# A change to a kernel

A Trainium2 kernel in Tile for eight cores. Each change is traced through the code before it is run; then its result is given, and at the end why.

## The inputs

From the reference program:

~~~python
D_MODEL = 1024
BATCH = 1
SEQ = 256
DEPTH = 1
EPS = 1e-5
NEG_INF = -1e30
A_HEADS = 8
A_HEAD_DIM = 64
A_WIDTH = A_HEADS * A_HEAD_DIM
A_PATTERNS = ((128, 1), (512, 4), (2048, 16))
A_QBLOCK = 64
B_HEADS = 8
B_NOPE = 64
B_ROPE = 32
B_V = 64
B_WIDTH = B_HEADS * B_V
Q_LORA = 256
KV_LORA = 128
ROPE_THETA = 10000.0
B_QBLOCK = 128
OFF_QA = 0
OFF_KA = OFF_QA + A_WIDTH
OFF_VA = OFF_KA + A_WIDTH
OFF_CQ = OFF_VA + A_WIDTH
OFF_CKV = OFF_CQ + Q_LORA
OFF_KR = OFF_CKV + KV_LORA
OFF_GA = OFF_KR + B_ROPE
OFF_GB = OFF_GA + D_MODEL
IN_COLS = OFF_GB + D_MODEL
N_EXPERTS = 32
TOP_K = 4
D_EXPERT = D_MODEL
SWIGLU_LIMIT = 7.0
SWIGLU_ALPHA = 1.702
MOE_BLOCK = 256
kernel_name = "hybrid_dilated_mla_moe_encoder"
_drawn_inputs = setup_float32
def setup_float32(seed: int = 0) -> dict:
    key = jax.random.key(0)
    ks = jax.random.split(key, 20)
    n = jax.random.normal
    f = jnp.float32
    return {
        "x": n(ks[0], (BATCH, SEQ, D_MODEL), f),
        "norm1_g": 1.0 + 0.02 * n(ks[1], (DEPTH, D_MODEL), f),
        "w_in": n(ks[2], (DEPTH, D_MODEL, IN_COLS), f) * D_MODEL ** -0.5,
        "q_a_norm_g": 1.0 + 0.02 * n(ks[3], (DEPTH, Q_LORA), f),
        "kv_a_norm_g": 1.0 + 0.02 * n(ks[4], (DEPTH, KV_LORA), f),
        "w_uq": n(ks[5], (DEPTH, Q_LORA, B_HEADS, B_NOPE + B_ROPE), f) * Q_LORA ** -0.5,
        "w_uk": n(ks[6], (DEPTH, KV_LORA, B_HEADS, B_NOPE), f) * KV_LORA ** -0.5,
        "w_uv": n(ks[7], (DEPTH, KV_LORA, B_HEADS, B_V), f) * KV_LORA ** -0.5,
        "w_a_out": n(ks[8], (DEPTH, A_WIDTH, D_MODEL), f) * A_WIDTH ** -0.5,
        "w_b_out": n(ks[9], (DEPTH, B_WIDTH, D_MODEL), f) * B_WIDTH ** -0.5,
        "w_o": n(ks[10], (DEPTH, D_MODEL, D_MODEL), f) * D_MODEL ** -0.5,
        "norm2_g": 1.0 + 0.02 * n(ks[11], (DEPTH, D_MODEL), f),
        "w_router": n(ks[12], (DEPTH, D_MODEL, N_EXPERTS), f) * D_MODEL ** -0.5,
        "b_router": 0.01 * n(ks[13], (DEPTH, N_EXPERTS), f),
        "w_gate_up": n(ks[14], (DEPTH, N_EXPERTS, D_MODEL, 2 * D_EXPERT), f) * D_MODEL ** -0.5,
        "b_gate_up": 0.02 * n(ks[15], (DEPTH, N_EXPERTS, 2 * D_EXPERT), f),
        "w_down": n(ks[16], (DEPTH, N_EXPERTS, D_EXPERT, D_MODEL), f) * D_EXPERT ** -0.5,
        "b_down": 0.02 * n(ks[17], (DEPTH, N_EXPERTS, D_MODEL), f),
        "final_g": 1.0 + 0.02 * n(ks[18], (D_MODEL,), f),
    }
def setup_float32(seed=0):
    import zlib
    import numpy as np
    out = dict(_drawn_inputs(seed))
    spreads = {}
    factors = {'q_a_norm_g': 8.0,
     'kv_a_norm_g': 5.21,
     'b_gate_up': 5.153,
     'b_down': 24.136,
     'final_g': 24.584,
     'norm2_g': 3.252,
     'b_router': 4.075}
    for name, (base, spread) in spreads.items():
        noise = np.random.default_rng([zlib.crc32(name.encode()), seed]).standard_normal(out[name].shape)
        drawn = base * np.exp(spread * noise) if base else spread * noise
        out[name] = __import__('jax').numpy.asarray(drawn.astype(out[name].dtype))
    for name, factor in factors.items():
        out[name] = (out[name] * factor).astype(out[name].dtype)
    return out
def setup_inputs():
    return {k: jnp.asarray(v).astype(jnp.bfloat16) for k, v in setup_float32(0).items()}
~~~

## The kernel

This version passes the check below.

~~~python
import numpy as np
import ml_dtypes
import concourse.bass as bass
from concourse import mybir
BF = mybir.dt.bfloat16
F32 = mybir.dt.float32
ALU = mybir.AluOpType
ACTF = mybir.ActivationFunctionType
AX = mybir.AxisListType
G = [list(range(8))]
EPS = 1e-5
CAP = 64
NA = 12
NB = 6
HOLD = (5, 7, 9)
WARM = (4, 10, 12)
OFF_CQ, OFF_GA, OFF_GB = 1536, 1952, 2976
S8 = ("core_a", "core_b", "hbm")
def input_shard_spec():
    return {
        "w_uq": (None, None, S8, None),
        "w_uk": (None, None, S8, None),
        "w_uv": (None, None, S8, None),
        "w_a_out": (None, None, S8),
        "w_b_out": (None, None, S8),
        "w_o": (None, None, S8),
        "w_router": (None, S8, None),
        "w_gate_up": (None, S8, None, None),
        "b_gate_up": (None, S8, None),
        "w_down": (None, S8, None, None),
        "b_down": (None, S8, None),
    }
def _consts():
    p = np.arange(128)
    i = np.arange(256)
    upper = (p[:, None] <= p[None, :]).astype(np.float64)
    ones = np.ones((128, 128))
    iota1 = np.broadcast_to(np.arange(1, CAP + 1), (128, CAP))
    d = np.abs(i[:, None] - i[None, :])
    cnt = (d <= 64).astype(int) + (d % 4 == 0) + (d % 16 == 0)
    cmul = cnt.reshape(2, 128, 256).transpose(1, 0, 2).reshape(128, 512)
    wide = np.zeros((128, 196))
    wide[p, 67 + 4 * (p % 16)] = 1
    cb = np.concatenate([upper, ones, iota1, wide, cmul], axis=1)
    core = []
    for c in range(8):
        slope = 2.0 ** (-(c + 1.0))
        bias = np.where(cnt > 0, -8.0 * slope * d, -8e30)
        bias = bias.reshape(2, 128, 256).transpose(1, 0, 2).reshape(128, 512)
        oh = np.zeros((128, 8))
        oh[:, c] = 1
        core.append(np.concatenate([bias, oh], axis=1))
    pair = (p[:, None] // 4 == p[None, :] // 4).astype(np.float64)
    inv = 10000.0 ** (-np.arange(0, 32, 2, dtype=np.float64) / 32)
    ang = inv[:, None] * i[None, :]
    cs = np.concatenate([np.tile(np.cos(ang), (2, 1)), np.tile(np.sin(ang), (2, 1))], axis=1)
    return (
        cb.astype(ml_dtypes.bfloat16),
        np.stack(core).astype(ml_dtypes.bfloat16),
        pair.astype(np.float32),
        cs.astype(np.float32),
    )
def kernel(tc, ins, outs):
    nc = tc.nc
    out = outs[0]
    cb_np, core_np, pair_np, cs_np = _consts()
    cb_d = nc.inline_tensor(cb_np, name="cb_const")
    core_d = nc.inline_tensor(core_np, name="core_const")
    pair_d = nc.inline_tensor(pair_np, name="pair_const")
    cs_d = nc.inline_tensor(cs_np, name="cs_const")
    pid = nc.sync.partition_id()
    from contextlib import ExitStack
    st = ExitStack()
    with st:
        pool = st.enter_context(tc.sbuf_pool(name="keep", bufs=1))
        wpool = st.enter_context(tc.sbuf_pool(name="wts", bufs=NA))
        pp_ = tc.psum_pool(name="ps", bufs=8)
        psum = pp_.__enter__()
        fp = tc.sbuf_pool(name="front", bufs=1)
        front = fp.__enter__()
        def ps(shape, dt=F32, name="pst"):
            return psum.tile(shape, dt, name=name, tag="ps")
        x = ins["x"][0]
        w_in = ins["w_in"][0]
        xs = front.tile([128, 2, 1024], BF, name="xs")
        for t in range(2):
            nc.sync.dma_start(out=xs[:, t, :], in_=x[t * 128:(t + 1) * 128, :])
        vr = front.tile([19, 128], BF, name="vr")
        for o, n, v in ((0, 8, ins["norm1_g"][0]), (8, 8, ins["norm2_g"][0]), (16, 2, ins["q_a_norm_g"][0]), (18, 1, ins["kv_a_norm_g"][0])):
            nc.scalar.dma_start(out=vr[o:o + n, :], in_=v.rearrange("(k p) -> k p", p=128))
        identf = front.tile([128, 128], F32, name="identf")
        nc.gpsimd.memset(identf[:], 1.0)
        nc.gpsimd.affine_select(out=identf[:], in_=identf[:], compare_op=ALU.is_equal, fill=0.0, base=0, pattern=[[-1, 128]], channel_multiplier=1)
        identt = pool.tile([128, 128], BF, name="identt")
        nc.gpsimd.tensor_copy(identt[:], identf[:])
        ident = identt[:]
        onesf = front.tile([128, 128], F32, name="onesf")
        mhalf = pool.tile([128, 4], F32, name="mhalf")
        wrm = pool.tile([128, 512], BF, name="wrm")
        wqk = front.tile([128, 8, 2, 96], BF, name="wqk")
        for j in range(2):
            nc.sync.dma_start(out=wqk[:, :, j, 0:64], in_=w_in[:, bass.ds(pid * 64 + 512 * j, 64)].rearrange("(k p) c -> p k c", p=128))
        nc.scalar.dma_start(out=wqk[:, :, 0, 64:96], in_=w_in[:, OFF_CQ + 384:OFF_CQ + 416].rearrange("(k p) c -> p k c", p=128))
        wl = front.tile([128, 8, 384], BF, name="wl")
        nc.sync.dma_start(out=wl[:], in_=w_in[:, OFF_CQ:OFF_CQ + 384].rearrange("(k p) c -> p k c", p=128))
        core = pool.tile([128, 520], BF, name="core")
        nc.sync.dma_start(out=core[:], in_=core_d[bass.ds(pid, 1), :, :].rearrange("o p c -> (o p) c"))
        abias = core[:, 0:512].rearrange("p (t j) -> p t j", t=2)
        onehot = core[:, 512:520]
        csn = front.tile([128, 512], F32, name="csn")
        nc.sync.dma_start(out=csn[64:96, :], in_=cs_d[:, :])
        cb = pool.tile([128, cb_np.shape[1]], BF, name="cb")
        nc.sync.dma_start(out=cb[:], in_=cb_d[:, :])
        upper = cb[:, 0:128]
        ones = cb[:, 128:256]
        iota1 = cb[:, 256:256 + CAP]
        wide = cb[:, 320:516]
        cmul = cb[:, 516:1028].rearrange("p (t j) -> p t j", t=2)
        wuq = front.tile([128, 2, 96], BF, name="wuq")
        nc.sync.dma_start(out=wuq[:], in_=ins["w_uq"][0].rearrange("(k p) h e -> p k (h e)", p=128))
        wuk = front.tile([128, 64], BF, name="wuk")
        nc.sync.dma_start(out=wuk[:], in_=ins["w_uk"][0].rearrange("p h e -> p (h e)"))
        wuv = front.tile([128, 64], BF, name="wuv")
        nc.sync.dma_start(out=wuv[:], in_=ins["w_uv"][0].rearrange("p h e -> p (h e)"))
        wv = front.tile([128, 8, 64], BF, name="wv")
        nc.sync.dma_start(out=wv[:], in_=w_in[:, bass.ds(pid * 64 + 1024, 64)].rearrange("(k p) c -> p k c", p=128))
        wg = front.tile([128, 8, 2, 128], BF, name="wg")
        for j, off in enumerate((OFF_GA, OFF_GB)):
            nc.sync.dma_start(out=wg[:, :, j, :], in_=w_in[:, bass.ds(pid * 128 + off, 128)].rearrange("(k p) c -> p k c", p=128))
        wao = front.tile([128, 8, 128], BF, name="wao")
        nc.sync.dma_start(out=wao[0:64], in_=ins["w_a_out"][0].rearrange("(h e) c -> e h c", e=64))
        nc.sync.dma_start(out=wao[64:128], in_=ins["w_b_out"][0].rearrange("(h e) c -> e h c", e=64))
        xc = front.tile([128, 2, 128], BF, name="xc")
        nc.sync.dma_start(out=xc[:], in_=x[:, bass.ds(pid * 128, 128)].rearrange("(t p) c -> p t c", p=128))
        wo = front.tile([128, 8, 128], BF, name="wo")
        nc.sync.dma_start(out=wo[:], in_=ins["w_o"][0].rearrange("(k p) c -> p k c", p=128))
        g2c = front.tile([128, 1], BF, name="g2c")
        nc.sync.dma_start(out=g2c[:], in_=ins["norm2_g"][0, bass.ds(pid * 128, 128)].rearrange("(p o) -> p o", o=1))
        wr = front.tile([128, 32], BF, name="wr")
        nc.gpsimd.dma_start(out=wr[:], in_=ins["w_router"][0])
        brt = front.tile([128, 32], BF, name="brt")
        nc.gpsimd.dma_start(out=brt[:], in_=ins["b_router"][0:1, :].to_broadcast([128, 32]))
        bgr = front.tile([64, 128], BF, name="bgr")
        nc.gpsimd.dma_start(out=bgr[:], in_=ins["b_gate_up"][0].rearrange("e (k p) -> (e k) p", p=128))
        bdn = pool.tile([4, 1024], BF, name="bdn")
        nc.gpsimd.dma_start(out=bdn[:], in_=ins["b_down"][0])
        pair = pool.tile([128, 128], F32, name="pair")
        nc.gpsimd.dma_start(out=pair[:], in_=pair_d[:, :])
        fgr = front.tile([4, 256], BF, name="fgr")
        nc.gpsimd.dma_start(out=fgr[:], in_=ins["final_g"].rearrange("(q c) -> q c", q=4))
        prev = []
        chunks = {}
        def stream(wp, e, kind, idx, after=None):
            wt = wp.tile([128, 8, 512], BF, name="wt", tag="wt")
            if kind == "d":
                src = ins["w_down"][0, e, :, idx * 512:(idx + 1) * 512]
            else:
                off = (0 if kind == "g" else 1024) + idx * 512
                src = ins["w_gate_up"][0, e, :, off:off + 512]
            pieces = 4 if (e, kind, idx) == (3, "d", 1) else 1
            n = 8 // pieces
            for q in range(pieces):
                d = nc.sync.dma_start(out=wt[:, q * n:(q + 1) * n, :], in_=src[q * n * 128:(q + 1) * n * 128, :].rearrange("(k p) f -> p k f", p=128))
                if q:
                    prev.append(d)
                    continue
                link(d, after)
            chunks[(e, kind, idx)] = wt
        def link(d, after):
            if after is not None:
                tc.add_manual_dep(d.ins, after.ins.name, mybir.DependencyInfo(mybir.DependencyClass.Sync, mybir.DependencyReason.DATA), reason="exchange first")
            if len(prev) >= 2:
                tc.add_manual_dep(d.ins, prev[-2].ins.name, mybir.DependencyInfo(mybir.DependencyClass.Sync, mybir.DependencyReason.DATA), reason="stream depth")
            prev.append(d)
        order = [(e, k, i) for e in range(4) for (k, i) in (("g", 0), ("u", 0), ("g", 1), ("u", 1), ("d", 0), ("d", 1))]
        hold = {}
        for o in order[:HOLD[0]]:
            stream(wpool, *o)
        ET = mybir.EngineType
        man = tc.manual_schedule(engines={ET.PE, ET.DVE, ET.Activation})
        man.__enter__()
        nc.vector.memset(wrm[:], 0.0)
        nc.vector.memset(onesf[:], 1.0)
        nc.vector.memset(mhalf[:], -0.5)
        pw = ps([128, 512], name="pw")
        def warm(n, src=None):
            for _ in range(n):
                l = wrm[:, 0:128] if src is None else src
                nc.tensor.matmul(pw[:], l, wrm[:], start=True, stop=True)
        warm(7)
        ssq = front.tile([128, 2], F32, name="ssq")
        xj = front.tile([128, 2, 1024], BF, name="xj", tag="mt")
        hT32 = front.tile([128, 8, 256], F32, name="hT32", tag="t8")
        hT = front.tile([128, 2, 8, 256], BF, name="hT")
        e1 = front.tile([128, 2], F32, name="e1")
        rs1 = front.tile([128, 2], F32, name="rs1")
        pvc = ps([128, 19], BF, name="pvc")
        nc.tensor.transpose(pvc[:], vr[:], ident[0:19, 0:19])
        vc = pool.tile([128, 19], F32, name="vc")
        nc.vector.tensor_copy(vc[:], pvc[:])
        g2 = vc[:, 8:16]
        g1b = vc[:, 0:8].unsqueeze(2).to_broadcast([128, 8, 128])
        tk = [slice(0, 128), slice(128, 256)]
        for t in range(2):
            nc.scalar.activation(xj[:, t, :], xs[:, t, :], ACTF.Square, accum_out=ssq[:, t:t + 1])
        for t in range(2):
            pt = ps([128, 8, 128], BF, name="pt")
            for k in range(8):
                nc.tensor.transpose(pt[:, k, :], xs[:, t, k * 128:(k + 1) * 128], ident)
            nc.vector.tensor_tensor(hT32[:, :, tk[t]], pt[:], g1b, ALU.mult)
            nc.scalar.copy(hT[:, 0, :, tk[t]], hT32[:, :, tk[t]])
        warm(6)
        nc.vector.tensor_scalar(e1[:], ssq[:], 1.0 / 1024, EPS, ALU.mult, ALU.add)
        nc.gpsimd.tensor_tensor(rs1[:], e1[:], mhalf[:, 0:2], ALU.pow)
        for t in range(2):
            nc.vector.tensor_tensor(hT[:, 1, :, tk[t]], hT32[:, :, tk[t]], hT[:, 0, :, tk[t]], ALU.subtract)
        nc.vector.tensor_scalar(e1[:], e1[:], EPS, None, ALU.mult)
        grp = front.tile([128, 4, 2, 256], F32, name="grp", tag="t8")
        r1, r2, p0, p1 = (grp[:, i] for i in range(4))
        diag = front.tile([128, 2, 128], F32, name="diag")
        for t in range(2):
            nc.vector.tensor_scalar(diag[:, t, :], identf[:], rs1[:, t:t + 1], None, ALU.mult)
        nc.gpsimd.tensor_scalar(wqk[:, :, 1, 64:80], wqk[:, :, 0, 80:96], -1.0, None, ALU.mult)
        nc.gpsimd.tensor_copy(wqk[:, :, 1, 80:96], wqk[:, :, 0, 64:80])
        wuqs = front.tile([128, 2, 32], BF, name="wuqs")
        nc.gpsimd.tensor_scalar(wuqs[:, :, 0:16], wuq[:, :, 80:96], -1.0, None, ALU.mult)
        nc.gpsimd.tensor_copy(wuqs[:, :, 16:32], wuq[:, :, 64:80])
        def proj(dst, lhs, vs=(0, 1)):
            for v in vs:
                for k in range(8):
                    nc.tensor.matmul(dst, lhs(k), hT[:, v, k, :], start=(v == 0 and k == 0), stop=(v == 1 and k == 7))
        def split(dst, src):
            nc.scalar.copy(dst[0], src)
            nc.vector.tensor_tensor(dst[1], src, dst[0], ALU.subtract)
        pa = [ps([96, 256], name=f"pa{j}") for j in range(2)]
        plat = [ps([128, 256], name=f"plat{m}") for m in range(3)]
        for v in range(2):
            for j in range(2):
                proj(pa[j][:], lambda k: wqk[:, k, j, :], (v,))
        pR = ps([128, 256], name="pR")
        nc.tensor.matmul(pR[:], onesf[:], diag[:].rearrange("p t j -> p (t j)"), start=True, stop=True)
        R1 = front.tile([128, 256], F32, name="R1")
        nc.scalar.copy(R1[:], pR[:])
        R1b = R1[:].unsqueeze(1).to_broadcast([128, 2, 256])
        cs1 = front.tile([128, 2, 256], F32, name="cs1")
        csv = csn[64:96, :].rearrange("p (s n) -> p s n", s=2)
        nc.gpsimd.tensor_tensor(cs1[64:96], csv, R1[64:96].unsqueeze(1).to_broadcast([32, 2, 256]), ALU.mult)
        qka = front.tile([64, 2, 256], F32, name="qka")
        for j in range(2):
            nc.vector.tensor_tensor(qka[:, j, :], pa[j][0:64], R1[0:64], ALU.mult)
        sq = front.tile([128, 3, 256], F32, name="sq")
        cnh = [front.tile([128, 3, 256], BF, name=f"cnh{v}") for v in range(2)]
        rsl = front.tile([128, 2, 2], F32, name="rsl")
        diag2 = front.tile([128, 2, 128], F32, name="diag2")
        scq = front.tile([128, 2], F32, name="scq")
        R2 = front.tile([64, 256], F32, name="R2")
        qkb = front.tile([128, 2, 256], F32, name="qkb")
        vab = front.tile([128, 2, 2, 64], F32, name="vab")
        def lat(m):
            proj(plat[m][:], lambda k: wl[:, k, m * 128:(m + 1) * 128])
        def late_evac(m):
            gv = vc[:, 16 + m:17 + m]
            nc.scalar.activation(cnh[0][:, m, :], plat[m][:], ACTF.Copy, scale=gv)
            nc.vector.scalar_tensor_tensor(cnh[1][:, m, :], plat[m][:], gv, cnh[0][:, m, :], ALU.mult, ALU.subtract)
            nc.scalar.activation(sq[:, m, :], plat[m][:], ACTF.Square)
        def rowstat(w, ms):
            pst = ps([128, 2], name=f"pstat{w}")
            for t in range(2):
                for m in ms:
                    nc.tensor.matmul(pst[:, t:t + 1], sq[:, m, tk[t]], onesf[:, 0:1], start=(m == ms[0]), stop=(m == ms[-1]))
            return pst
        def rowscale(w, pst, width):
            nc.vector.scalar_tensor_tensor(rsl[:, w, :], pst[:], 1.0 / width, e1[:], ALU.mult, ALU.add)
            nc.gpsimd.tensor_tensor(rsl[:, w, :], rsl[:, w, :], mhalf[:, 0:2], ALU.pow)
        lat(2)
        late_evac(2)
        nc.vector.tensor_tensor(r1[64:96, 1], pa[0][64:96], cs1[64:96, 0], ALU.mult)
        nc.vector.tensor_tensor(r2[64:96, 1], pa[1][64:96], cs1[64:96, 1], ALU.mult)
        nc.gpsimd.tensor_tensor(qkb[64:96, 1], r1[64:96, 1], r2[64:96, 1], ALU.add)
        sa = [ps([128, 256], name=f"sa{t}") for t in range(2)]
        for t in range(2):
            nc.tensor.matmul(sa[t][:], qka[:, 0, tk[t]], qka[:, 1, :], start=True, stop=False)
            nc.tensor.matmul(sa[t][:], ident, abias[:, t, :], start=False, stop=True)
        st1 = rowstat(1, (2,))
        nm0 = front.tile([128, 2], F32, name="nm0")
        l0 = front.tile([128, 2], F32, name="l0")
        for t in range(2):
            nc.vector.tensor_reduce(nm0[:, t:t + 1], sa[t][:], AX.X, ALU.max, negate=True)
            nc.vector.tensor_scalar(nm0[:, t:t + 1], nm0[:, t:t + 1], 0.125, None, ALU.mult)
            nc.scalar.activation(p0[:, t, :], sa[t][:], ACTF.Exp, bias=nm0[:, t:t + 1], scale=0.125)
        rowscale(1, st1, 128)
        for t in range(2):
            nc.vector.scalar_tensor_tensor(p0[:, t, :], p0[:, t, :], 1.0, cmul[:, t, :], ALU.mult, ALU.mult, accum_out=l0[:, t:t + 1])
        lat(0)
        late_evac(0)
        for t in range(2):
            nc.vector.tensor_scalar(diag2[:, t, :], identf[:], rsl[:, 1, t:t + 1], None, ALU.mult)
        nc.vector.reciprocal(l0[:], l0[:])
        for t in range(2):
            nc.vector.tensor_scalar(p0[:, t, :], p0[:, t, :], l0[:, t:t + 1], None, ALU.mult)
        pkn = ps([64, 256], name="pkn")
        for v in range(2):
            nc.tensor.matmul(pkn[:], wuk[:], cnh[v][:, 2, :], start=(v == 0), stop=(v == 1))
        lat(1)
        late_evac(1)
        pR2 = ps([64, 256], name="pR2")
        nc.tensor.matmul(pR2[:], onesf[:, 0:64], diag2[:].rearrange("p t j -> p (t j)"), start=True, stop=True)
        nc.scalar.copy(R2[:], pR2[:])
        nc.vector.tensor_tensor(qkb[0:64, 1, :], pkn[:], R2[:], ALU.mult)
        po = ps([128, 256], name="po")
        def transp(which, p):
            pp = ps([128, 2, 256], F32, name="pp")
            pT = front.tile([128, 2, 256], F32, name=f"pT{which}", tag="pT")
            for t in range(2):
                for j in range(2):
                    nc.tensor.transpose(pp[:, j, tk[t]], p[:, t, j * 128:(j + 1) * 128], identf[:])
            nc.scalar.copy(pT[:], pp[:])
            return pT
        def weigh(which, pT):
            for j in range(2):
                nc.tensor.matmul(po[which * 64:which * 64 + 64, :], vab[:, which, j, :], pT[:, j, :], start=(j == 0), stop=(j == 1))
        pT0 = transp(0, p0)
        pqk = ps([128, 256], name="pqk")
        pqs = ps([128, 256], name="pqs")
        for n in range(4):
            v, k = divmod(n, 2)
            nc.tensor.matmul(pqs[64:96, :], wuqs[:, k, :], cnh[v][:, k, :], start=(n == 0), stop=(n == 3))
        for n in range(4):
            v, k = divmod(n, 2)
            nc.tensor.matmul(pqk[0:96, :], wuq[:, k, :], cnh[v][:, k, :], start=(n == 0), stop=(n == 3))
        nc.vector.tensor_tensor(r2[64:96, 0], pqs[64:96], csv[:, 1], ALU.mult)
        nc.scalar.copy(qkb[0:64, 0, :], pqk[0:64, :])
        nc.vector.tensor_tensor(r1[64:96, 0], pqk[64:96], csv[:, 0], ALU.mult)
        nc.vector.tensor_tensor(qkb[64:96, 0], r1[64:96, 0], r2[64:96, 0], ALU.add)
        st0 = rowstat(0, (0, 1))
        rowscale(0, st0, 256)
        nc.vector.tensor_scalar(scq[:], rsl[:, 0, :], 96.0 ** -0.5, None, ALU.mult)
        sb = [ps([128, 256], name=f"sb{t}") for t in range(2)]
        for t in range(2):
            nc.tensor.matmul(sb[t][:], qkb[0:96, 0, tk[t]], qkb[0:96, 1, :], start=True, stop=True)
        pv = [ps([128, 2, 64], name=f"pv{w}") for w in range(2)]
        for t in range(2):
            for v in range(2):
                for k in range(8):
                    nc.tensor.matmul(pv[0][:, t, :], hT[:, v, k, tk[t]], wv[:, k, :], start=(v == 0 and k == 0), stop=(v == 1 and k == 7))
            for v in range(2):
                nc.tensor.matmul(pv[1][:, t, :], cnh[v][:, 2, tk[t]], wuv[:], start=(v == 0), stop=(v == 1))
        nm1 = front.tile([128, 2], F32, name="nm1")
        l1 = front.tile([128, 2], F32, name="l1")
        for t in range(2):
            nc.vector.tensor_reduce(nm1[:, t:t + 1], sb[t][:], AX.X, ALU.max, negate=True)
            nc.vector.tensor_tensor(nm1[:, t:t + 1], nm1[:, t:t + 1], scq[:, t:t + 1], ALU.mult)
            nc.scalar.activation(p1[:, t, :], sb[t][:], ACTF.Exp, bias=nm1[:, t:t + 1], scale=scq[:, t:t + 1], accum_out=l1[:, t:t + 1])
        for t in range(2):
            nc.vector.reciprocal(l1[:, t:t + 1], l1[:, t:t + 1])
            nc.vector.tensor_scalar(p1[:, t, :], p1[:, t, :], l1[:, t:t + 1], None, ALU.mult)
        for t in range(2):
            nc.scalar.mul(vab[:, 0, t, :], pv[0][:, t, :], rs1[:, t:t + 1])
        weigh(0, pT0)
        for t in range(2):
            nc.vector.tensor_scalar(vab[:, 1, t, :], pv[1][:, t, :], rsl[:, 1, t:t + 1], None, ALU.mult)
        pT1 = transp(1, p1)
        weigh(1, pT1)
        osb = front.tile([128, 2, 256], BF, name="osb")
        nc.scalar.copy(osb[:, 0], po[:])
        hold["o"] = nc.vector.tensor_tensor(osb[:, 1], po[:], osb[:, 0], ALU.subtract)
        def gather(cc, i, dst, src):
            inc = cc.remote_dma_broadcast_einops(dst[:], src, remote_sem=cc.sems[i], repeat="R p f -> S p R f")
            cc.wait_inc(cc.sems[i], inc, acquire=[dst[:]])
        ev_o = front.tile([128, 8, 512], BF, name="ev_o")
        ev_m = front.tile([128, 8, 512], BF, name="ev_m")
        ev_x = pool.tile([128, 8, 194], F32, name="ev_x")
        c1 = tc.collective(replica_groups=G, shared_outs=[ev_o[:], ev_m[:], ev_x[:]], sems=3)
        cc1 = c1.__enter__()
        gather(cc1, 0, ev_o, osb[:].rearrange("p v n -> p (v n)"))
        for i in range(HOLD[0], HOLD[1]):
            stream(wpool, *order[i], after=hold["o"] if i == HOLD[0] else None)
        xcT = front.tile([128, 256], F32, name="xcT")
        pxt = ps([128, 256], BF, name="pxt")
        for t in range(2):
            nc.tensor.transpose(pxt[:, tk[t]], xc[:, t, :], ident)
        pbg = ps([128, 64], BF, name="pbg")
        nc.tensor.transpose(pbg[:], bgr[:], ident[0:64, 0:64])
        sel4 = front.tile([4, 32, 4], BF, name="sel4")
        nc.gpsimd.tensor_copy(sel4[:], ident[0:4, 0:4].unsqueeze(1).to_broadcast([4, 32, 4]))
        pfg = ps([128, 256], name="pfg")
        nc.tensor.matmul(pfg[:], sel4[:].rearrange("p a q -> p (a q)"), fgr[:], start=True, stop=True)
        pgt = ps([128, 2, 256], name="pgt")
        for j in range(2):
            proj(pgt[:, j, :], lambda k: wg[:, k, j, :])
        nc.vector.tensor_copy(xcT[:], pxt[:])
        wrg = front.tile([128, 32], F32, name="wrg")
        nc.vector.tensor_scalar(wrg[:], wr[:], g2c[:], None, ALU.mult)
        bgu = pool.tile([128, 4, 16], F32, name="bgu")
        nc.scalar.copy(bgu[:].rearrange("p e k -> p (e k)"), pbg[:])
        fgb = pool.tile([128, 256], BF, name="fgb")
        nc.scalar.copy(fgb[:], pfg[:])
        tg = front.tile([128, 2, 256], F32, name="tg")
        nc.vector.tensor_tensor(tg[:], pgt[:], R1b, ALU.mult)
        nc.scalar.activation(tg[:], tg[:], ACTF.Tanh, scale=0.5)
        warm(WARM[0])
        py = [ps([128, 256], name=f"py{j}") for j in range(2)]
        for n in range(16):
            v, h = divmod(n, 8)
            for j in range(2):
                nc.tensor.matmul(py[j][:], wao[j * 64:j * 64 + 64, h, :], ev_o[j * 64:j * 64 + 64, h, v * 256:(v + 1) * 256], start=(n == 0), stop=(n == 15))
        mt = front.tile([128, 2, 256], F32, name="mt")
        for j in range(2):
            nc.vector.scalar_tensor_tensor(mt[:, j], tg[:, j], 1.0, py[j][:], ALU.add, ALU.mult)
        ms = front.tile([128, 256], F32, name="ms")
        nc.vector.tensor_tensor(ms[:], mt[:, 0, :], mt[:, 1, :], ALU.add)
        mrg = front.tile([128, 2, 256], BF, name="mrg")
        nc.scalar.copy(mrg[:, 0], ms[:])
        hold["m"] = nc.vector.tensor_tensor(mrg[:, 1], ms[:], mrg[:, 0], ALU.subtract)
        warm(WARM[1], mrg[:, 1, 0:128])
        gather(cc1, 1, ev_m, mrg[:].rearrange("p v n -> p (v n)"))
        for i in range(HOLD[1], HOLD[2]):
            stream(wpool, *order[i], after=hold["m"] if i == HOLD[1] else None)
        px1 = ps([128, 256], name="px1")
        for n in range(16):
            v, k = divmod(n, 8)
            nc.tensor.matmul(px1[:], wo[:, k, :], ev_m[:, k, v * 256:(v + 1) * 256], start=(n == 0), stop=(n == 15))
        x1T = front.tile([128, 256], F32, name="x1T")
        nc.vector.scalar_tensor_tensor(x1T[:], px1[:], 0.5, xcT[:], ALU.mult, ALU.add)
        px2 = ps([128, 2, 128], name="px2")
        prt = ps([128, 2, 32], name="prt")
        pay = front.tile([128, 194], F32, name="pay")
        pf = pay[:, 128:194].rearrange("p (t l) -> p t l", t=2)
        for t in range(2):
            nc.tensor.transpose(px2[:, t, :], x1T[:, tk[t]], identf[:])
        for t in range(2):
            nc.tensor.matmul(prt[:, t, :], x1T[:, tk[t]], wrg[:], start=True, stop=True)
        for t in range(2):
            nc.scalar.activation(hT[:, 0, t, 0:128], px2[:, t, :], ACTF.Square, accum_out=pf[:, t, 32:33])
        nc.vector.tensor_copy(pay[:, 0:128].bitcast(BF), px2[:].rearrange("p t c -> p (t c)"))
        hold["x"] = nc.vector.tensor_copy(pf[:, :, 0:32], prt[:])
        warm(WARM[2], pay[:, 0:64].bitcast(BF))
        gather(cc1, 2, ev_x, pay[:])
        c1.__exit__(None, None, None)
        xv = ev_x[:, :, 0:128].bitcast(BF)
        for i in range(HOLD[2], NA):
            stream(wpool, *order[i], after=hold["x"] if i == HOLD[2] else None)
        L = pool.tile([128, 2, 33], F32, name="L")
        nc.vector.tensor_reduce(L[:].rearrange("p t l -> p (t l)"), ev_x[:, :, 128:194].rearrange("p r l -> p l r"), AX.X, ALU.add)
        rs2 = pool.tile([128, 2], F32, name="rs2")
        nc.vector.tensor_scalar(rs2[:].unsqueeze(2), L[:, :, 32:33], 1.0 / 1024, EPS, ALU.mult, ALU.add)
        nc.gpsimd.tensor_tensor(rs2[:], rs2[:], mhalf[:, 0:2], ALU.pow)
        lg = pool.tile([128, 2, 32], F32, name="lg")
        top = pool.tile([128, 2, 8], F32, name="top")
        nv0 = pool.tile([128, 2], F32, name="nv0")
        ex = pool.tile([128, 2, 32], F32, name="ex")
        sm = pool.tile([128, 2], F32, name="sm")
        for t in range(2):
            nc.vector.scalar_tensor_tensor(lg[:, t, :], L[:, t, 0:32], rs2[:, t:t + 1], brt[:], ALU.mult, ALU.add)
            nc.vector.max(top[:, t, :], lg[:, t, :])
        exm = pool.tile([128, 2, 8, 4], F32, name="exm")
        ohb = onehot.unsqueeze(2).to_broadcast([128, 8, 4])
        for t in range(2):
            nc.vector.tensor_tensor(exm[:, t], lg[:, t, :].rearrange("p (r e) -> p r e", e=4), ohb, ALU.mult)
        el = pool.tile([128, 2, 4], F32, name="el")
        nc.vector.tensor_reduce(el[:], exm[:].rearrange("p t r e -> p t e r"), AX.X, ALU.add)
        mk = pool.tile([128, 2, 4], BF, name="mk")
        nc.vector.tensor_tensor(mk[:], el[:], top[:, :, 3:4].to_broadcast([128, 2, 4]), ALU.is_ge)
        pcs = ps([128, 2, 4], name="pcs")
        nc.tensor.matmul(pcs[:, 0, :], upper, mk[:, 0, :], start=True, stop=True)
        nc.tensor.matmul(pcs[:, 1, :], ones, mk[:, 0, :], start=True, stop=False)
        nc.tensor.matmul(pcs[:, 1, :], upper, mk[:, 1, :], start=False, stop=True)
        pos = pool.tile([128, 2, 4], F32, name="pos")
        nc.vector.tensor_tensor(pos[:], pcs[:], mk[:], ALU.mult)
        sel = pool.tile([128, 8, CAP], BF, name="sel")
        nc.vector.tensor_tensor(sel[:], iota1.unsqueeze(1).to_broadcast([128, 8, CAP]), pos[:].rearrange("p t e -> p (t e)").unsqueeze(2).to_broadcast([128, 8, CAP]), ALU.is_equal)
        selr = pool.tile([128, 2, 4 * CAP], BF, name="selr")
        for t in range(2):
            nc.vector.tensor_scalar(selr[:, t, :], sel[:, t * 4:(t + 1) * 4, :].rearrange("p e s -> p (e s)"), rs2[:, t:t + 1], None, ALU.mult)
        nc.vector.tensor_scalar(nv0[:].unsqueeze(2), top[:, :, 0:1], -1.0, None, ALU.mult)
        gl = pool.tile([128, 2, 4], BF, name="gl")
        for t in range(2):
            nc.scalar.activation(ex[:, t, :], lg[:, t, :], ACTF.Exp, bias=nv0[:, t:t + 1])
            nc.vector.scalar_tensor_tensor(ex[:, t, :], lg[:, t, :], top[:, t, 3:4], ex[:, t, :], ALU.is_ge, ALU.mult, accum_out=sm[:, t:t + 1])
            nc.scalar.activation(el[:, t, :], el[:, t, :], ACTF.Exp, bias=nv0[:, t:t + 1])
        nc.vector.reciprocal(sm[:], sm[:])
        nc.vector.tensor_tensor(el[:], el[:], sm[:].unsqueeze(2).to_broadcast([128, 2, 4]), ALU.mult)
        nc.vector.tensor_tensor(gl[:], el[:], mk[:], ALU.mult)
        selg = pool.tile([128, 8, 2, CAP], BF, name="selg")
        nc.gpsimd.tensor_tensor(selg[:], sel[:].unsqueeze(2).to_broadcast([128, 8, 2, CAP]), gl[:].rearrange("p t e -> p (t e)").unsqueeze(2).unsqueeze(3).to_broadcast([128, 8, 2, CAP]), ALU.mult)
        man.__exit__(None, None, None)
        fp.__exit__(None, None, None)
        late = st.enter_context(tc.sbuf_pool(name="late", bufs=1, reuse_waits="tile"))
        work = st.enter_context(tc.sbuf_pool(name="work", bufs=2, reuse_waits="tile"))
        wpool2 = st.enter_context(tc.sbuf_pool(name="wts2", bufs=NB, reuse_waits="tile"))
        for i, o in enumerate(order[NA:]):
            stream(wpool2 if i < NB else wpool, *o)
        xg = late.tile([128, 8, 4 * CAP], BF, name="xg")
        for b in range(4):
            pg = ps([128, 2, 256], name="pg")
            for j in range(2):
                r = b * 2 + j
                for t in range(2):
                    nc.tensor.matmul(pg[:, j, :], xv[:, r, t * 128:(t + 1) * 128], selr[:, t, :], start=(t == 0), stop=(t == 1))
            if b % 2 == 0:
                nc.vector.tensor_tensor(xg[:, b * 2:b * 2 + 2, :], pg[:], g2[:, b * 2:b * 2 + 2].unsqueeze(2).to_broadcast([128, 2, 256]), ALU.mult)
            else:
                for j in range(2):
                    nc.scalar.mul(xg[:, b * 2 + j, :], pg[:, j, :], g2[:, b * 2 + j:b * 2 + j + 1])
        pp_.__exit__(None, None, None)
        acc_ = st.enter_context(tc.psum_pool(name="acc", bufs=1, reuse_waits="tile"))
        psum = st.enter_context(tc.psum_pool(name="ps2", bufs=4, reuse_waits="tile"))
        acc = [[acc_.tile([128, 2, 256], F32, name=f"acc{h}{g}") for g in range(2)] for h in range(2)]
        zrow = late.tile([1, 512], BF, name="zrow")
        nc.gpsimd.memset(zrow[:], 0.0)
        yin = late.tile([128, 2, 8, 128], BF, name="yin")
        for t in range(2):
            nc.gpsimd.tensor_tensor(yin[:, t], xv[:, :, t * 128:(t + 1) * 128], onehot.unsqueeze(2).to_broadcast([128, 8, 128]), ALU.mult)
        sgT = late.tile([128, 4, 256], BF, name="sgT")
        gT = late.tile([4, 256], BF, name="gT")
        def prep():
            for pr in range(2):
                pst = ps([128, 2, 256], BF, name="pst2")
                for j in range(2):
                    for t in range(2):
                        nc.tensor.transpose(pst[:, j, t * 128:(t + 1) * 128], selg[:, t * 4 + pr * 2 + j].rearrange("p d s -> p (d s)"), ident)
                nc.scalar.copy(sgT[:, pr * 2:pr * 2 + 2, :], pst[:])
            pgT = ps([4, 256], BF, name="pgT")
            for t in range(2):
                nc.tensor.transpose(pgT[:, t * 128:(t + 1) * 128], gl[:, t, :], ident)
            nc.scalar.copy(gT[:], pgT[:])
            for h in range(2):
                for g in range(2):
                    q = h * 2 + g
                    c = slice(q * 256, (q + 1) * 256)
                    nc.tensor.matmul(acc[h][g][:], zrow[:, 0:128], zrow[:], start=True, stop=False)
                    for t in range(2):
                        nc.tensor.matmul(acc[h][g][:, t, :], ident, yin[:, t].rearrange("p r c -> p (r c)")[:, c], start=False, stop=False)
                        nc.tensor.matmul(acc[h][g][:, t, :], gT[:, t * 128:(t + 1) * 128], bdn[:, c], start=False, stop=False)
        def ship(h):
            nc.vector.tensor_copy(part[h][:, :, 0, :], acc[h][0][:])
            nc.scalar.copy(part[h][:, :, 1, :], acc[h][1][:])
            inc = cc2.remote_dma_broadcast_einops(rcv[h][:].rearrange("p t g c -> p t (g c)"), part[h][:].rearrange("p t g c -> p t (g c)"), remote_sem=cc2.sems[h], rearrange="R (S p) t c -> S (R p) t c")
            cc2.wait_inc(cc2.sems[h], inc, acquire=[rcv[h][:]])
        part = [late.tile([128, 2, 2, 256], BF, name=f"part{h}") for h in range(2)]
        rcv = [late.tile([128, 2, 2, 256], BF, name=f"rcv{h}") for h in range(2)]
        ev_f = late.tile([128, 8, 256], BF, name="ev_f")
        c2 = tc.collective(replica_groups=G, shared_outs=[rcv[0][:], rcv[1][:], ev_f[:]], sems=3)
        cc2 = c2.__enter__()
        man2 = tc.manual_schedule(engines={ET.PE, ET.DVE, ET.Activation})
        man2.__enter__()
        acts = {}
        def gateup_mm(e, hf):
            pgu = ps([128, 2, 4, CAP], name="pgu")
            for j, kind in enumerate("gu"):
                w = chunks[(e, kind, hf)]
                for f in range(4):
                    for k in range(8):
                        nc.tensor.matmul(pgu[:, j, f, :], w[:, k, f * 128:(f + 1) * 128], xg[:, k, e * CAP:(e + 1) * CAP], start=(k == 0), stop=(k == 7))
            return pgu
        def swiglu(e, hf, pgu):
            if hf == 0:
                acts[e] = work.tile([128, 8, CAP], BF, name="act")
            act = acts[e]
            gu = work.tile([128, 2, 4, CAP], F32, name="gu")
            bv = bgu[:, e, :].rearrange("p (j h f) -> p j h f", j=2, h=2)[:, :, hf, :]
            th = work.tile([128, 4 * CAP], F32, name="th")
            gg = gu[:, 0].rearrange("p f s -> p (f s)")
            uu = gu[:, 1].rearrange("p f s -> p (f s)")
            nc.vector.tensor_tensor(gu[:, 0], pgu[:, 0], bv[:, 0].unsqueeze(2).to_broadcast([128, 4, CAP]), ALU.add)
            nc.vector.tensor_scalar(gg, gg, 7.0, None, ALU.min)
            nc.scalar.activation(th[:], gg, ACTF.Tanh, scale=0.851)
            nc.vector.tensor_tensor(gu[:, 1], pgu[:, 1], bv[:, 1].unsqueeze(2).to_broadcast([128, 4, CAP]), ALU.add)
            nc.vector.tensor_scalar(uu, uu, 7.0, -7.0, ALU.min, ALU.max)
            nc.vector.scalar_tensor_tensor(gg, th[:], 1.0, gg, ALU.add, ALU.mult)
            nc.vector.scalar_tensor_tensor(act[:, hf * 4:(hf + 1) * 4, :].rearrange("p f s -> p (f s)"), uu, 1.0, gg, ALU.add, ALU.mult)
        def gateup(e, hf):
            swiglu(e, hf, gateup_mm(e, hf))
        def down_mm(e, h):
            w = chunks[(e, "d", h)]
            pd = ps([128, 256], name="pd")
            for k in range(8):
                for g in range(2):
                    nc.tensor.matmul(pd[g * 64:g * 64 + 64, :], acts[e][:, k, :], w[:, k, g * 256:(g + 1) * 256], start=(k == 0), stop=(k == 7))
            ys = work.tile([128, 256], BF, name="ys")
            nc.scalar.mul(ys[:], pd[:], 0.5)
            return ys
        def combine(e, h, ys):
            for t in range(2):
                for g in range(2):
                    r = slice(g * 64, g * 64 + 64)
                    nc.tensor.matmul(acc[h][g][:, t, :], sgT[r, e, t * 128:(t + 1) * 128], ys[r, :], start=False, stop=(e == 3 and t == 1))
        gateup(0, 0)
        gateup(0, 1)
        prep()
        for e in range(4):
            if e < 3:
                gateup(e + 1, 0)
            y0 = down_mm(e, 0)
            if e == 3:
                combine(e, 0, y0)
                ship(0)
                y1 = down_mm(e, 1)
                combine(e, 1, y1)
                ship(1)
            else:
                y1 = down_mm(e, 1)
                gateup(e + 1, 1)
                combine(e, 0, y0)
                combine(e, 1, y1)
        pf2 = ps([128, 256], name="pf2")
        n = 0
        for h in range(2):
            for g in range(2):
                for t in range(2):
                    off = 67 - t * 64 - (h * 2 + g)
                    nc.tensor.matmul(pf2[:], wide[:, off:off + 128], rcv[h][:, t, g, :], start=(n == 0), stop=(n == 7))
                    n += 1
        fss = pool.tile([128, 1], F32, name="fss")
        fj = late.tile([128, 256], F32, name="fj")
        nc.scalar.activation(fj[:], pf2[:], ACTF.Square, accum_out=fss[:])
        pfs = ps([128, 1], name="pfs")
        nc.tensor.matmul(pfs[:], pair[:], fss[:], start=True, stop=True)
        frs = pool.tile([128, 1], F32, name="frs")
        nc.vector.tensor_scalar(frs[:], pfs[:], 1.0 / 1024, EPS, ALU.mult, ALU.add)
        nc.gpsimd.tensor_tensor(frs[:], frs[:], mhalf[:, 0:1], ALU.pow)
        fo = late.tile([128, 256], BF, name="fo")
        nc.vector.scalar_tensor_tensor(fo[:], pf2[:], frs[:], fgb[:], ALU.mult, ALU.mult)
        gather(cc2, 2, ev_f, fo[:])
        c2.__exit__(None, None, None)
        man2.__exit__(None, None, None)
        ov = out[0].flatten().rearrange("(t r m c) -> t m r c", t=2, r=8, m=64)
        for t in range(2):
            eng = nc.scalar if t else nc.sync
            eng.dma_start(out=ov[t], in_=ev_f[t * 64:(t + 1) * 64, :, :])
~~~

## The check

Each version is built for the chip and then run in the instruction-level simulator with its race detector on. The run must end, and the outputs must be finite and agree with the reference within bounds. A version can fail by a data race, a semaphore race, a deadlock, NaN or inf, wrong values, a read of memory that it has not written, or a refusal by the build. The simulator fills memory that was never written with NaN and refuses most reads of bytes that still belong to an earlier tile. Tile gives a tile its slot at its first write; tiles of one tag take their slots in the order in which the code first writes them, while other ready work may be reordered; a deadlock over slots is found when the kernel is built. The race detector takes semaphore waits and drains, with what follows from them, as order. Queue order serves between TensorE's matmuls and transposes, except in the row-tile case below; on another engine it does not order a compute instruction's write after an earlier compute instruction's read, whatever the distance. It also counts as data races, when nothing orders them, two engines on one PSUM bank and 32-partition quadrant, reads included; two matmuls from different row tiles of one tiling mode into one bank and quadrant; and two Pool instructions in which different Q7 cores both read or both write the same 16 partitions, the cores being counted from each operand's start partition. A wait on an engine's compute instruction covers its earlier compute instructions. Most reads of SBUF or PSUM bytes last written under another tensor's name are refused, padding included.

## Change 1, to the kernel above

~~~diff
--- before.py
+++ after.py
@@ -13,7 +13,7 @@
 NA = 12
 NB = 6
 HOLD = (5, 7, 9)
-WARM = (4, 10, 12)
+WARM = (4, 10, 10, 10)
 OFF_CQ, OFF_GA, OFF_GB = 1536, 1952, 2976
 S8 = ("core_a", "core_b", "hbm")
 def input_shard_spec():
@@ -157,19 +157,19 @@
             else:
                 off = (0 if kind == "g" else 1024) + idx * 512
                 src = ins["w_gate_up"][0, e, :, off:off + 512]
-            pieces = 4 if (e, kind, idx) == (3, "d", 1) else 1
+            pieces = 4 if (e, kind, idx) == (3, "d", 1) else 2 if after is not None and after is hold.get("o") else 1
             n = 8 // pieces
             for q in range(pieces):
                 d = nc.sync.dma_start(out=wt[:, q * n:(q + 1) * n, :], in_=src[q * n * 128:(q + 1) * n * 128, :].rearrange("(k p) f -> p k f", p=128))
-                if q:
-                    prev.append(d)
-                    continue
-                link(d, after)
+                if q == 0:
+                    link(d, None if pieces == 2 else after)
+                else:
+                    link(d, after if pieces == 2 else None, pieces == 2)
             chunks[(e, kind, idx)] = wt
-        def link(d, after):
+        def link(d, after, throttle=True):
             if after is not None:
                 tc.add_manual_dep(d.ins, after.ins.name, mybir.DependencyInfo(mybir.DependencyClass.Sync, mybir.DependencyReason.DATA), reason="exchange first")
-            if len(prev) >= 2:
+            if throttle and len(prev) >= 2:
                 tc.add_manual_dep(d.ins, prev[-2].ins.name, mybir.DependencyInfo(mybir.DependencyClass.Sync, mybir.DependencyReason.DATA), reason="stream depth")
             prev.append(d)
         order = [(e, k, i) for e in range(4) for (k, i) in (("g", 0), ("u", 0), ("g", 1), ("u", 1), ("d", 0), ("d", 1))]
@@ -442,6 +442,7 @@
             stream(wpool, *order[i], after=hold["x"] if i == HOLD[2] else None)
         L = pool.tile([128, 2, 33], F32, name="L")
         nc.vector.tensor_reduce(L[:].rearrange("p t l -> p (t l)"), ev_x[:, :, 128:194].rearrange("p r l -> p l r"), AX.X, ALU.add)
+        warm(WARM[3], L[:].rearrange("p t l -> p (t l)")[:, 0:64].bitcast(BF))
         rs2 = pool.tile([128, 2], F32, name="rs2")
         nc.vector.tensor_scalar(rs2[:].unsqueeze(2), L[:, :, 32:33], 1.0 / 1024, EPS, ALU.mult, ALU.add)
         nc.gpsimd.tensor_tensor(rs2[:], rs2[:], mhalf[:, 0:2], ALU.pow)
@@ -506,8 +507,6 @@
         acc_ = st.enter_context(tc.psum_pool(name="acc", bufs=1, reuse_waits="tile"))
         psum = st.enter_context(tc.psum_pool(name="ps2", bufs=4, reuse_waits="tile"))
         acc = [[acc_.tile([128, 2, 256], F32, name=f"acc{h}{g}") for g in range(2)] for h in range(2)]
-        zrow = late.tile([1, 512], BF, name="zrow")
-        nc.gpsimd.memset(zrow[:], 0.0)
         yin = late.tile([128, 2, 8, 128], BF, name="yin")
         for t in range(2):
             nc.gpsimd.tensor_tensor(yin[:, t], xv[:, :, t * 128:(t + 1) * 128], onehot.unsqueeze(2).to_broadcast([128, 8, 128]), ALU.mult)
@@ -528,9 +527,8 @@
                 for g in range(2):
                     q = h * 2 + g
                     c = slice(q * 256, (q + 1) * 256)
-                    nc.tensor.matmul(acc[h][g][:], zrow[:, 0:128], zrow[:], start=True, stop=False)
                     for t in range(2):
-                        nc.tensor.matmul(acc[h][g][:, t, :], ident, yin[:, t].rearrange("p r c -> p (r c)")[:, c], start=False, stop=False)
+                        nc.tensor.matmul(acc[h][g][:, t, :], ident, yin[:, t].rearrange("p r c -> p (r c)")[:, c], start=(t == 0), stop=False)
                         nc.tensor.matmul(acc[h][g][:, t, :], gT[:, t * 128:(t + 1) * 128], bdn[:, c], start=False, stop=False)
         def ship(h):
             nc.vector.tensor_copy(part[h][:, :, 0, :], acc[h][0][:])
@@ -540,7 +538,8 @@
         part = [late.tile([128, 2, 2, 256], BF, name=f"part{h}") for h in range(2)]
         rcv = [late.tile([128, 2, 2, 256], BF, name=f"rcv{h}") for h in range(2)]
         ev_f = late.tile([128, 8, 256], BF, name="ev_f")
-        c2 = tc.collective(replica_groups=G, shared_outs=[rcv[0][:], rcv[1][:], ev_f[:]], sems=3)
+        ev_s = late.tile([128, 8, 1], F32, name="ev_s")
+        c2 = tc.collective(replica_groups=G, shared_outs=[rcv[0][:], rcv[1][:], ev_f[:], ev_s[:]], sems=4)
         cc2 = c2.__enter__()
         man2 = tc.manual_schedule(engines={ET.PE, ET.DVE, ET.Activation})
         man2.__enter__()
@@ -611,6 +610,9 @@
                     off = 67 - t * 64 - (h * 2 + g)
                     nc.tensor.matmul(pf2[:], wide[:, off:off + 128], rcv[h][:, t, g, :], start=(n == 0), stop=(n == 7))
                     n += 1
+        fo = late.tile([128, 256], BF, name="fo")
+        nc.vector.tensor_tensor(fo[:], pf2[:], fgb[:], ALU.mult)
+        gather(cc2, 2, ev_f, fo[:])
         fss = pool.tile([128, 1], F32, name="fss")
         fj = late.tile([128, 256], F32, name="fj")
         nc.scalar.activation(fj[:], pf2[:], ACTF.Square, accum_out=fss[:])
@@ -619,12 +621,16 @@
         frs = pool.tile([128, 1], F32, name="frs")
         nc.vector.tensor_scalar(frs[:], pfs[:], 1.0 / 1024, EPS, ALU.mult, ALU.add)
         nc.gpsimd.tensor_tensor(frs[:], frs[:], mhalf[:, 0:1], ALU.pow)
-        fo = late.tile([128, 256], BF, name="fo")
-        nc.vector.scalar_tensor_tensor(fo[:], pf2[:], frs[:], fgb[:], ALU.mult, ALU.mult)
-        gather(cc2, 2, ev_f, fo[:])
+        gather(cc2, 3, ev_s, frs[:])
         c2.__exit__(None, None, None)
+        ov = out[0].flatten().rearrange("(t r m c) -> t m r c", t=2, r=8, m=64)
+        for r in range(8):
+            if r in (3, 7):
+                nc.scalar.mul(ev_f[:, r, :], ev_f[:, r, :], ev_s[:, r, :])
+            else:
+                nc.vector.tensor_scalar(ev_f[:, r, :], ev_f[:, r, :], ev_s[:, r, :], None, ALU.mult)
+        for hr in range(2):
+            for t in range(2):
+                eng = nc.scalar if t else nc.sync
+                eng.dma_start(out=ov[t, :, hr * 4:hr * 4 + 4, :], in_=ev_f[t * 64:(t + 1) * 64, hr * 4:hr * 4 + 4, :])
         man2.__exit__(None, None, None)
-        ov = out[0].flatten().rearrange("(t r m c) -> t m r c", t=2, r=8, m=64)
-        for t in range(2):
-            eng = nc.scalar if t else nc.sync
-            eng.dma_start(out=ov[t], in_=ev_f[t * 64:(t + 1) * 64, :, :])
~~~

### Trace

1. The diff, hunk by hunk.
   - `WARM` gains a fourth entry.
   - `stream` and `link`: two pieces for the tile whose `after` is `hold["o"]`, and a `throttle` flag.
   - A new `warm(WARM[3], L...)` after the `L` reduce: SBUF tile `L`, PSUM tile `pw`.
   - `zrow`, its memset and its four opening matmuls go. The `yin` matmul takes `start=(t == 0)` on the `acc` banks.
   - New tile `ev_s` [128, 8, 1] F32 joins `shared_outs`; `sems` goes to 4.
   - `fo` becomes `pf2*fgb` and is gathered early on sem 2. `frs` is gathered on sem 3 into `ev_s`.
   - `ev_f` is scaled in place per `r`. Four output DMAs now sit inside `man2`.

2. Streaming. With `HOLD[0]` = 5, `order[5]` is (0, "d", 1), so `pieces` = 2 and n = 4. Piece 0 writes `wt[:, 0:4, :]` with `link(d, None)`, waiting on `prev[-2]`. Piece 1 writes `wt[:, 4:8, :]` with `link(d, after, True)`, waiting on `hold["o"]` and on `prev[-2]`. Rows are 0:512 and 512:1024, so the tile is fully covered. For i = 6, `prev[-2]` is piece 0; for i = 7 it is piece 1. Every edge points backwards. For (3, "d", 1), q = 0 keeps the throttle and q = 1..3 only append, as before. Could the early piece block the exchange? It waits only on an earlier load, so no cycle arises.

3. Removed `zrow`. `acc[h][g]` is 2·256·4 = 2048 bytes, one bank. Formerly a K = 1 matmul zeroed all 512 columns and set their bits. Now, for q = 0: t = 0 `yin` with start clears the whole bank's bits over four quadrants and writes columns 0..255. The `gT` t = 0 matmul adds. The t = 1 `yin` matmul has start False and lands on columns 256..511. Does it add to stale data? The Trainium skill's PSUM page states that `first_mm` clears bits over the whole 2 KiB bank and that a matmul without it overwrites where the bit is clear. So t = 1 overwrites, `gT` t = 1 adds, and `combine` adds later. TensorE writes land in issue order, and the manual schedule keeps that order. No other start enters these banks, and q = 3 is the same. All 512 columns are written before `ship` reads. The group closes.

4. Tail arithmetic. `fo` reads `pf2` (one PSUM operand) and `fgb` in SBUF, which is legal on VectorE. ScalarE Square reads the same `pf2` bank with no data edge. Could that be a bank conflict? Tile serializes two engines' accesses to one bank of a tensor, reads included, so these two are ordered. `frs` is per partition. `ev_f[p, r]` and `ev_s[p, r]` both come from partition p of core r, so the factor matches its row. The result is rounded to bf16 twice, a small error.

5. Collective. Each core sends gather 2 before its wait on sem 2, and gather 3 depends only on local `pf2`, so no core waits for a message that another withholds. Sems 0..3 each have one use. `ev_s` is 32 bytes per partition, written by all eight cores under `ev_s` and acquired before the reads. The in-place scaling follows the acquire of `ev_f`. No further remote write to it exists, since sem 2 counts all of them.

6. Output. r = 3 and 7 go to ScalarE, the rest to VectorE, on disjoint columns. The DMA for hr = 0 reads r 0..3 and hr = 1 reads 4..7. On the ACT queue both multiplies precede the two DMAs, and VectorE's share never waits on those DMAs. Shapes are [64, 4, 256] on both sides. Tile's waits cover the data edges.

7. The new warm-up. `L` is [128, 66] F32 flat; `[:, 0:64].bitcast(BF)` gives 128 bf16 columns, a legal 128×128 stationary operand. `L` is written by the reduce just before, in full. `pw` keeps its `ps` slot longer. No tile of that tag is first written between `warm(WARM[2])` and this call, and `pcs` and `pg` come after, with seven other slots. Space and order hold.

8. What values does that operand carry? The earlier calls pass `mrg[:, 1, 0:128]`, true bf16, and `pay[:, 0:64].bitcast(BF)`, whose bytes were written as bf16 by `nc.vector.tensor_copy(pay[:, 0:128].bitcast(BF), ...)`. `L` is different: apart from the sums of squares in column 32 of each half, it is the F32 sum of eight router partials that come from fp32 matmuls. Each word splits into two bf16 halves. The high half is finite. The low half is the 16 low mantissa bits, read as sign, 8 exponent bits and 7 mantissa bits. Those bits are essentially arbitrary after fp32 products and sums. The exponent field is all ones with chance near 1/256.

9. Count: 128 partitions × 64 words = 8192 low halves, so about 32 expected NaN or infinite weights; none at all has chance near e^-32. Does the zero moving operand `wrm` save it? Zero times infinity is NaN and zero times NaN is NaN. `out = lhsT.T @ rhs` sums over the partitions, so any output row of `pw` whose weight column holds one becomes NaN across 512 columns. The 64 low-half columns hold 128 values each, so about four in ten are hit.

10. Does it reach an output? Nothing reads `pw`, and each warm matmul uses `start=True`. When the slot passes to a later tile, that tile's first matmul also overwrites. The outputs stay finite, then. The check, however, fails a version by NaN or inf without limiting that to outputs, and this NaN is an instruction result of TensorE on every core and every schedule.

11. Weighing. Stream pieces, `acc` start flags, the split gather and the scaling all close. The one fault found is the F32 tile read as bf16 weights, met at the first warm matmul after the `L` reduce, ahead of all tail changes. It is certain numerically; what remains open is whether a non-finite value in an unread PSUM tile is caught. The forecast is that NaN on the way stops this version. Were it to pass, the riskiest access would be the start False matmul on the second half of `acc`, closed by the whole-bank clear at t = 0.

Verdict before the run: it produces NaN or inf (chance of passing: 36 in 100).

### Result

The version produced NaN or inf.

~~~text
concourse.bass_interp.WorkerFailure: Worker process crashed during simulation: 1 (exit code 1), 4 (exit code 1), 6 (exit code 1)
Worker 1 raised bass_rust.NonfiniteError: the PE array's copy of I-673's weights has 33 nan elements, 0.201416015625%
(The other workers' errors are in this exception's `raised`, and on stderr.)
~~~

## Trying a fix

Steps 8 and 9 found this: worker 1's 33 NaN weights in I-673 match about 32 expected among 128×128 = 16384 (0.2014%). The `warm(WARM[3], L...)` call needs finite bf16 that arrives with gather 2; `xv[:, 0, 0:128]` supplies it, from bf16 payload columns.

~~~diff
--- before.py
+++ after.py
@@ -443,5 +443,5 @@
         L = pool.tile([128, 2, 33], F32, name="L")
         nc.vector.tensor_reduce(L[:].rearrange("p t l -> p (t l)"), ev_x[:, :, 128:194].rearrange("p r l -> p l r"), AX.X, ALU.add)
-        warm(WARM[3], L[:].rearrange("p t l -> p (t l)")[:, 0:64].bitcast(BF))
+        warm(WARM[3], xv[:, 0, 0:128])
         rs2 = pool.tile([128, 2], F32, name="rs2")
         nc.vector.tensor_scalar(rs2[:].unsqueeze(2), L[:, :, 32:33], 1.0 / 1024, EPS, ALU.mult, ALU.add)
~~~

The payload was written as bf16 by VectorE, and the `pg` matmuls already load the same view, so no arbitrary mantissa half reaches the array. The ten warm matmuls now wait for gather 2 directly instead of the reduce; shapes, `pw` and slot order stay. Left open is what the first fault hid, among it the start flags on `acc`, the early gather of `fo`, the 4-byte rows into `ev_s`, the in-place scaling and the output DMAs. Steps 3 to 6 close these. Chance of passing: 85 in 100.

The patched version passed the check.

The pass confirms that the weights were the fault, and that nothing the first fault hid stops the rest in the simulator; no hunk was tested alone and the patched version was not run on a chip. The patch cures the fault with real bf16 data. It gives up the order after the `L` reduce, so the ten matmuls may run beside it. A bf16 copy of 64 columns of `L`, repeated to fill the 128 that `pw` needs, would keep that order, for one more instruction.

## Why change 1 failed

A stationary operand is whatever its bytes say in the dtype of the view: a bitcast converts nothing. The earlier warm calls that name a source were safe because `mrg`, and the part of `pay` that they read, had been written as bf16; this call was the first to view computed fp32 words that way.

In the code the NaN goes only to `pw`, which nothing reads, and a later tile in its slot opens with a start matmul or a transpose. The Trainium skill's PSUM page says `first_mm` overwrites. On a chip the outputs would not be harmed, and only the checker objects.

The trace in hindsight. The forecast was right, and steps 8 and 9 decided it. Step 11 left open whether a non-finite value in an unread PSUM tile is caught; the message shows that the checker refuses NaN already in the PE array's copy of the weights, and it names no product. The doubts on the stream pieces, the `acc` start flags, the split gather and the scaling are settled for the simulator by the patched version, which leaves those lines untouched.

To carry over. When a dummy matmul takes its weights through a bitcast, check that the bytes are finite when read in that dtype, as finite values written in it are: the low halves of computed fp32 words read as bf16 give NaN or infinity about once in 256.
